# A change to a kernel

A Trainium2 kernel in Tile. Each change is traced through the code before it is run; then its result is given, and at the end why.

## The inputs

From the reference program:

~~~python
D_MODEL = 1024
BATCH = 1
SEQ = 256
DEPTH = 1
MEM_LEN = 256
CHUNK = 64
ML_HEADS = 4
ML_DV = D_MODEL // ML_HEADS
ML_DQK = ML_DV // 2
ML_QK_W = ML_HEADS * ML_DQK
ML_V_W = ML_HEADS * ML_DV
GDN_DK = 128
GDN_DV = 128
GDN_QK_HEADS = D_MODEL // GDN_DK
GDN_V_HEADS = 2 * GDN_QK_HEADS
GDN_QK_W = GDN_QK_HEADS * GDN_DK
GDN_V_W = GDN_V_HEADS * GDN_DV
GDN_CONV_CH = 2 * GDN_QK_W + GDN_V_W
CONV_K = 4
XA_HEADS = 4
XA_DH = D_MODEL // XA_HEADS
N_EXPERTS = 32
TOP_K = 4
D_EXPERT = D_MODEL
SWIGLU_LIMIT = 7.0
SWIGLU_ALPHA = 1.702
MOE_BLOCK = 256
DN_ALPHA = (2 * DEPTH) ** 0.25
DN_BETA = (8 * DEPTH) ** -0.25
LN_EPS = 1e-5
RMS_EPS = 1e-6
IN_SPLITS = (ML_QK_W, ML_QK_W, ML_V_W, ML_V_W, 2 * ML_HEADS,
             GDN_CONV_CH, GDN_V_W, GDN_V_HEADS, GDN_V_HEADS, D_MODEL, D_MODEL)
IN_W = sum(IN_SPLITS)
kernel_name = 'hybrid_mlstm_gdn_xattn_moe_deepnorm'
~~~

The reference program's inputs, by name, type and shape:

~~~text
x: float32 [1, 256, 1024]
mem: float32 [1, 256, 1024]
ln_in_g: float32 [1024]
ln_in_b: float32 [1024]
w_in: float32 [1, 1024, 11304]
ml_gate_bias: float32 [1, 8]
ml_norm_g: float32 [1, 1024]
gdn_conv_w: float32 [1, 4, 4096]
gdn_a_log: float32 [1, 16]
gdn_dt_bias: float32 [1, 16]
gdn_norm_g: float32 [1, 128]
w_branch_ml: float32 [1, 1024, 1024]
w_branch_gdn: float32 [1, 2048, 1024]
w_mix_out: float32 [1, 1024, 1024]
ln1_g: float32 [1, 1024]
ln1_b: float32 [1, 1024]
xa_wq: float32 [1, 1024, 1024]
xa_wk: float32 [1, 1024, 1024]
xa_wv: float32 [1, 1024, 1024]
xa_wo: float32 [1, 1024, 1024]
ln2_g: float32 [1, 1024]
ln2_b: float32 [1, 1024]
w_router: float32 [1, 1024, 32]
b_router: float32 [1, 32]
w_gu: float32 [1, 32, 1024, 2048]
b_gu: float32 [1, 32, 2048]
w_dn: float32 [1, 32, 1024, 1024]
b_dn: float32 [1, 32, 1024]
ln3_g: float32 [1, 1024]
ln3_b: float32 [1, 1024]
~~~

## The kernel

This version passes the check below. Parts that the changes do not touch are left out, as marked.

~~~python
from contextlib import ExitStack
import concourse.bass as bass
import concourse.tile as tile
from concourse import mybir
from concourse._compat import with_exitstack
F32 = mybir.dt.float32
F32R = mybir.dt.float32r
BF16 = mybir.dt.bfloat16
I32 = mybir.dt.int32
U32 = mybir.dt.uint32
AF = mybir.ActivationFunctionType
OP = mybir.AluOpType
AX = mybir.AxisListType
PSUM = bass.MemoryType.PSUM
DRAM = bass.MemoryType.DRAM
S = 256
D = 1024
KT = 8
CH = 64
NCH = S // CH
HQ = 8
HV = 16
MH = 4
NE = 32
CAP = 64
ALPHA = 2.0 ** 0.25
NEG = -1.0e30
SPIN = (6, 5)
RING = 23
ORD = "qqqkqkkkvvvvvvvvmmmmmmmm"
JY = 2
FILL = ["", "", "g", "", "u", ""]
IY = 4
R1 = 9
GB = 2
GR = 0
GK = 1
KD = (1, 0, 1, 0, 1, 1, 0, 1)
KS = 10
DS = 6
LN1Y = 2
GM_PRE = 3
R0 = 2
LY = 3
LY0 = 2
LY1 = 1
RY = [1, 0, 1, 2, 1, 2]
LK = 2
# ... lines 49 to 51 left out
    def __init__(self, w2d, r0, c0, x, tm=False, first=True, last=True, evac=None, before=None, after=None):
        self.w2d, self.r0, self.c0, self.x, self.tm = w2d, r0, c0, x, tm
        self.first, self.last, self.evac, self.before, self.after = first, last, evac, before, after
        self.ps, self.half_evac = None, None
@with_exitstack
def tile_layer(ctx: ExitStack, tc: tile.TileContext, A, out, stop=None):
# ... lines 58 to 62 left out
    const = ctx.enter_context(tc.tile_pool(name="const", bufs=1))
    keep = ctx.enter_context(tc.tile_pool(name="keep", bufs=1))
    dram = ctx.enter_context(tc.tile_pool(name="dram", bufs=1, space=DRAM))
    pctx = ctx.enter_context(ExitStack())
    psum = pctx.enter_context(tc.tile_pool(name="psum", bufs=1, space=PSUM))
    sm = ctx.enter_context(tc.tile_pool(name="small", bufs=2))
    rctx = ctx.enter_context(ExitStack())
    wpool = rctx.enter_context(tc.tile_pool(name="wpool", bufs=1, side="right"))
    act1 = rctx.enter_context(tc.tile_pool(name="act1", bufs=6, side="right"))
    tctx = ctx.enter_context(ExitStack())
    TMP = [tctx.enter_context(tc.tile_pool(name="tmp", bufs=9, side="right"))]
    lctx = ctx.enter_context(ExitStack())
    act2 = lctx.enter_context(tc.tile_pool(name="act2", bufs=9))
    mk_pool = lctx.enter_context(tc.tile_pool(name="mix_small", bufs=1))
    def ps_proj(name):
        return psum.tile([128, 512], F32, name=name, tag="pp", bufs=3)
    def ps_misc(name):
        return psum.tile([128, 512], F32, name=name, tag="pt", bufs=5)
    def a1(shape, dt, name):
        return act1.tile(shape, dt, name=name, tag="a1")
    def a2(shape, dt, name):
        return act2.tile(shape, dt, name=name, tag="a2")
    def t2(shape, name, dt=F32):
        return TMP[-1].tile(shape, dt, name=name, tag="t2")
    def bcast_row(dst, ap1d):
        nc.gpsimd.dma_start(dst, bass.AP(tensor=ap1d.tensor, offset=ap1d.offset, ap=[[0, 128], [1, D]]))
    def dump(t):
        nc.sync.dma_start(out[0].rearrange("(t p) d -> p t d", p=128), t)
    blocks = []
    sides = []
    def load(b, by_cols=False):
        b.raw = wpool.tile([128, KT, 256], F32, name="w_raw", tag="w_raw", bufs=2)
        b.hi, b.lo = [], []
        for c in range(2 if by_cols else 0):
            cs = slice(c * 128, (c + 1) * 128)
            nc.sync.dma_start(b.raw[:, :, cs],
                              b.w2d[b.r0:b.r0 + D, b.c0 + c * 128:b.c0 + (c + 1) * 128].rearrange("(k p) c -> p k c", p=128))
        for kh in range(0 if by_cols else 2):
            r0 = b.r0 + kh * 512
            nc.sync.dma_start(b.raw[:, 4 * kh:4 * kh + 4],
                              b.w2d[r0:r0 + 512, b.c0:b.c0 + 256].rearrange("(k p) c -> p k c", p=128))
    def split_part(b, c):
        if b.tm:
            shape, raw = [128, 4, 256], b.raw[:, 4 * c:4 * c + 4]
        else:
            shape, raw = [128, KT, 128], b.raw[:, :, c * 128:(c + 1) * 128]
        sp = wpool.tile([128, 2] + shape[1:], F32R, name="w_sp", tag="w_sp", bufs=4)
        hi, lo = sp[:, 0], sp[:, 1]
        nc.scalar.copy(hi, raw)
        nc.vector.tensor_sub(lo, raw, hi)
        b.hi.append(hi)
        b.lo.append(lo)
# ... lines 115 to 135 left out
    def step_sides():
        for g in list(sides):
            try:
                next(g)
            except StopIteration:
                sides.remove(g)
    def drain(g):
        if g in sides:
            for _ in g:
                pass
            sides.remove(g)
    def spawn(g):
        sides.append(g)
        try:
            next(g)
        except StopIteration:
            sides.remove(g)
        return g
    def run_blocks(seq, ahead=()):
        full = list(seq) + list(ahead)
        def get(i):
            return full[i] if i < len(full) else None
# ... lines 158 to 184 left out
    def evac_now(gen):
        for _ in gen:
            pass
    ident = const.tile([128, 128], F32, name="ident")
    imj = mk_pool.tile([128, 128], F32, name="imj")
    nc.gpsimd.iota(imj, pattern=[[1, 128]], base=0, channel_multiplier=-1, allow_small_or_imprecise_dtypes=True)
    nc.vector.tensor_scalar(ident, imj, 0.0, None, op0=OP.is_equal)
    ones = const.tile([128, 128], F32, name="ones")
    nc.vector.memset(ones, 1.0)
    eps_ln = const.tile([128, 1], F32, name="eps_ln")
    nc.vector.memset(eps_ln, 1e-5)
    tri = const.tile([128, 128], BF16, name="tri")
    nc.gpsimd.tensor_scalar(tri, imj, 0.0, None, op0=OP.is_gt)
    ones_b = const.tile([128, 128], BF16, name="ones_b")
    nc.gpsimd.memset(ones_b, 1.0)
    eps_rms = const.tile([128, 1], F32, name="eps_rms")
# ... lines 201 to 204 left out
    hres = keep.tile([128, 2, D], F32, name="hres")
    def affine_col(dst, src, g, b, on_act):
        if on_act:
            nc.scalar.activation(dst, src, AF.Identity, bias=b, scale=g)
        else:
            nc.vector.tensor_scalar(dst, src, g, b, op0=OP.mult, op1=OP.add)
# ... lines 211 to 226 left out
    def gen_affine(gb, g, b, n):
        bcast_row(gb[:, 0], g)
        bcast_row(gb[:, 1], b)
        for _ in range(n):
            yield
        for t in range(2):
            yield
            nc.vector.tensor_mul(hres[:, t], hres[:, t], gb[:, 0])
            yield
            nc.vector.tensor_add(hres[:, t], hres[:, t], gb[:, 1])
    def small_params():
        P = {}
# ... lines 239 to 241 left out
        rb = P["rb"] = mk_pool.tile([128, 2], F32, name="rb")
        nc.gpsimd.memset(rb, 0.0)
        def col(dst, ap, off, n, step):
            nc.gpsimd.dma_start(dst, bass.AP(tensor=ap.tensor, offset=ap.offset + off, ap=[[step, n], [1, 1]]))
# ... lines 246 to 250 left out
        P["smif"] = mk_pool.tile([128, KT, 8], F32, name="smif")
        P["sgab"] = mk_pool.tile([128, KT, 32], F32, name="sgab")
# ... lines 253 to 260 left out
    P = small_params()
# ... lines 262 to 265 left out
    mask128 = mk_pool.tile([128, 128], F32, name="mask128")
    nc.vector.tensor_scalar(mask128, imj, 0.0, NEG, op0=OP.is_lt, op1=OP.mult)
    mask_t = mk_pool.tile([128, CH], F32, name="mask_t")
    mask_n = mk_pool.tile([128, CH], F32, name="mask_n")
# ... lines 270 to 273 left out
    sel_m = mk_pool.tile([32 + MH, MH, 128], F32R, name="sel_m")
    sel_t = a2([48, HQ * 128 + S], F32R, "sel_p")
    sel_p = sel_t[:, :HQ * 128].rearrange("r (h a j) -> r h a j", h=HQ, a=2)
    r16 = mk_pool.tile([16, 2, HQ], F32, name="r16")
    nc.vector.tensor_copy(r16, ident[:16, :16].rearrange("r (p h) -> r p h", p=2))
    rst = mk_pool.tile([96, 2, 3, HQ], F32, name="rst")
# ... lines 280 to 282 left out
    sgn = mk_pool.tile([128, 1], F32, name="sgn")
# ... lines 284 to 296 left out
    kT_d = dram.tile([128, KT * S], F32, name="kT_d")
    memT_d = dram.tile([2, 128, KT * S], F32R, name="memT_d")
    C = {}
    def gen_ln_in():
        st = sm.tile([128, 2, 2, 6], F32, name="ln_st0")
        mv = sm.tile([128, 2, 4], F32, name="ln_mv0")
# ... lines 303 to 316 left out
        gbc = mk_pool.tile([128, 16], F32, name="gbc_in")
# ... lines 318 to 323 left out
    def ev_xk(u):
        def f(ps):
            nc.scalar.copy(kT_sp[:, 2 * u:2 * u + 2], ps)
            if u == 3:
                for i, m in enumerate((memT_hi, memT_lo)):
                    nc.gpsimd.dma_start(memT_d[i], m.rearrange("p k t -> p (k t)"))
                nc.gpsimd.dma_start(kT_d, kT_sp.rearrange("p k t -> p (k t)"))
            return
            yield
        return f
    def gen_rows0():
        fac = C["fac"] = mk_pool.tile([128, 1], F32, name="fac")
# ... lines 336 to 348 left out
        cw = C["cw"] = mk_pool.tile([128, 4, 32], F32, name="cw")
        nc.vector.tensor_copy(cw, pv[:, 0:128].rearrange("p (j t) -> p j t", j=4))
        ng = C["ng"] = mk_pool.tile([128, 9], F32, name="ng")
# ... lines 352 to 354 left out
    def gen_rows():
        rb, fac = P["rb"], C["fac"]
        ps = ps_misc("ps_small")
# ... lines 358 to 361 left out
        stack = C["stack"] = mk_pool.tile([96, S], F32, name="stack")
        nc.vector.memset(stack, 0.0)
        L = slice(64, 112)
        R = a2([128, 8, S], F32, "row_tmp")
# ... lines 366 to 406 left out
        gcol = C["gcol"] = mk_pool.tile([128, NCH, 3, HQ], F32, name="gcol")
        nc.vector.tensor_copy(gcol, pg)
        edec = C["edec"] = mk_pool.tile([128, NCH, HQ], F32, name="edec")
        nc.vector.tensor_sub(edec, gcol[:, :, 2], gcol[:, :, 0])
        nc.scalar.activation(edec, edec, AF.Exp)
        egam = C["egam"] = mk_pool.tile([128, NCH, HQ], F32, name="egam")
# ... lines 413 to 420 left out
        mcs = C["mcs"] = mk_pool.tile([32 + MH, S], F32R, name="mcs")
# ... lines 422 to 437 left out
        egt = C["egt"] = mk_pool.tile([128, NCH, HV], F32, name="egt")
        nc.scalar.activation(egt, pe1, AF.Exp)
        mflo = C["mflo"] = mk_pool.tile([128, 2, MH], F32, name="mflo")
        nc.scalar.activation(mflo, pc[:, :, 1], AF.Exp, scale=-1.0)
        mcol = C["mcol"] = mk_pool.tile([128, 2, MH], F32, name="mcol")
# ... lines 443 to 466 left out
    kq, vP, kdt = [], [], []
    ss = mk_pool.tile([128, NCH, 16], F32, name="ss")
    one_col = mk_pool.tile([128, 63], F32, name="one_col")
    nc.gpsimd.memset(one_col, 0.0)
    nc.gpsimd.memset(one_col[:, 31:32], 1.0)
    ss_sel = mk_pool.tile([64, 8, 2], F32, name="ss_sel")
# ... lines 473 to 476 left out
    b2 = mk_pool.tile([128, NCH, HQ], F32, name="b2")
    begam = mk_pool.tile([128, NCH, HQ], F32, name="begam")
    rbeta = mk_pool.tile([128, NCH, HQ], F32, name="rbeta")
    def conv_taps(ps, ch0):
        cw = C["cw"]
        y = t2([128, 2, S], "cv_y")
        for c in range(2):
            nc.scalar.activation(y[:, c], ps[:, c], AF.Copy, scale=cw[:, 3, ch0 + c:ch0 + c + 1])
        for j in range(1, 4):
            for c in range(2):
                nc.vector.scalar_tensor_tensor(y[:, c, j:], ps[:, c, :S - j], cw[:, 3 - j, ch0 + c:ch0 + c + 1],
                                               y[:, c, j:], op0=OP.mult, op1=OP.add)
        return y
# ... lines 490 to 537 left out
    def gen_kk():
        e_t, e_n, gcol = C["e_t"], C["e_n"], C["gcol"]
        yield
        t = sm.tile([128, NCH, HQ], F32, name="b2_t")
# ... lines 542 to 559 left out
    def gen_inv():
        a_n = C["e_n"]
        an2 = a_n.rearrange("p h c j -> p (h c) j")
        a_d = dram.tile([4, 32, 32, 32], F32, name="a_d")
# ... lines 564 to 586 left out
        xt_d = dram.tile([4, 32, 32, 32], F32, name="xt_d")
        x_d = dram.tile([2, 32, 32, 32], F32, name="x_d")
# ... lines 589 to 640 left out
    oss = mk_pool.tile([128, NCH, HQ], F32, name="oss")
    def gen_scan():
# ... lines 643 to 646 left out
        for c in range(NCH):
            V = {}
            def key_state(g):
                gs = slice(4 * g, 4 * g + 4)
                p = ps_misc("ps_ks").rearrange("p (h d) -> p h d", h=4)
                for k in range(4):
                    for par in range(2):
                        nc.tensor.matmul(p[par * 64:par * 64 + 64, k], kq[g][:, k, c, 0], st[:, 4 * g + k, par],
                                         start=True, stop=True)
                t1 = t2([128, 4, 128], "sc_t")
                nc.vector.tensor_mul(t1, p, begam[:, c, gs][:, :, None].to_broadcast([128, 4, 128]))
                nc.vector.tensor_sub(vP[g][:, :, c], vP[g][:, :, c], t1)
            def solve(g):
# ... lines 660 to 665 left out
                V[g] = t2([128, 4, 128], "vn")
                nc.scalar.copy(V[g], p)
                if c:
                    p = ps_misc("ps_qs").rearrange("p (h d) -> p h d", h=4)
                    for k in range(4):
                        for par in range(2):
                            nc.tensor.matmul(p[par * 64:par * 64 + 64, k], kq[g][:, k, c, 1], st[:, 4 * g + k, par],
                                             start=True, stop=True)
                    nc.vector.tensor_mul(vP[g][:, :, c], p, egam[:, c, gs][:, :, None].to_broadcast([128, 4, 128]))
# ... lines 675 to 719 left out
        t = sm.tile([128, NCH, HQ], F32, name="os_t")
# ... lines 721 to 735 left out
    M = {}
    def ev_mqk(u):
        def f(ps):
            if "qk" not in M:
                M["qk"] = a1([128, 2, MH, S], F32, "mqk")
            nc.scalar.activation(M["qk"][:, u // 2, 2 * (u % 2):2 * (u % 2) + 2], ps, AF.Copy,
                                 scale=1.0 if u < 2 else 128.0 ** -0.5)
            return
            yield
        return f
    def ev_mv(u):
        def f(ps):
            if "v" not in M:
                M["v"] = a1([128, 2, MH, 256], F32, "mvt")
            nc.scalar.copy(M["v"][:, :, u], ps)
            return
            yield
        return f
    def gen_mlstm():
        mqk, mvt, mc, mcol, mflo = M["qk"], M["v"], C["mcs"], C["mcol"], C["mflo"]
        hm = M["h"] = a1([128, 2, D], F32, "hm")
        v4 = mk_pool.tile([128, 3, MH, 2], F32, name="ml_v")
        E = {}
# ... lines 759 to 805 left out
    def ev_gm(u):
        def f(ps):
            if "gm" not in M:
                M["gm"] = a1([128, KT, S], F32, "gm")
            nc.scalar.activation(M["gm"][:, 2 * u:2 * u + 2], ps, AF.Sigmoid)
            return
            yield
        return f
    def ev_mo(u):
        def f(ps):
            drain(M["gen"])
            if "hT" not in M:
                M["hT"] = (a1([128, KT, S], F32R, "hmT_hi"), a1([128, KT, S], F32R, "hmT_lo"))
            hi, lo = M["hT"]
# ... lines 820 to 831 left out
            ks = slice(2 * u, 2 * u + 2)
            nc.scalar.copy(hi[:, ks], sg)
            nc.vector.tensor_sub(lo[:, ks], sg, hi[:, ks])
        return f
    def ev_yml(u):
        def f(ps):
            m = M["gm"][:, 2 * u:2 * u + 2]
            nc.vector.tensor_mul(m, m, ps)
            return
            yield
        return f
    og = []
    def ev_gz(u):
        def f(ps):
            drain(C["scan"])
            if len(og) <= u // 4:
                og.append((a2([128, KT, S], F32R, f"og_hi{u // 4}"), a2([128, KT, S], F32R, f"og_lo{u // 4}")))
            sg = t2([128, 2, S], "gate_s")
            nc.scalar.activation(sg, ps, AF.Silu)
            hi, lo = og[u // 4]
            ks = slice(2 * (u % 4), 2 * (u % 4) + 2)
            nc.vector.tensor_mul(sg, sg, C["oT"][u // 4][:, ks])
            yield
            nc.scalar.copy(hi[:, ks], sg)
            nc.vector.tensor_sub(lo[:, ks], sg, hi[:, ks])
        return f
    mT = []
    def ev_gg(u):
        def f(ps):
            if "gg" not in M:
                M["gg"] = a1([128, 4, 2, S], F32, "gg")
            nc.scalar.activation(M["gg"][:, u], ps, AF.Sigmoid)
            return
            yield
        return f
    def ev_yg(u):
        def f(ps):
            if not mT:
                mT.extend([a1([128, KT, S], F32R, "mT_hi"), a1([128, KT, S], F32R, "mT_lo")])
            sg = M["gg"][:, u]
            ks = slice(2 * u, 2 * u + 2)
            for c in range(2):
                nc.vector.tensor_mul(sg[:, c], sg[:, c], ps[c])
            nc.vector.tensor_add(sg, sg, M["gm"][:, ks])
            nc.scalar.copy(mT[0][:, ks], sg)
            nc.vector.tensor_sub(mT[1][:, ks], sg, mT[0][:, ks])
            return
            yield
        return f
    LN = {}
    def ev_res(which, u):
        def f(ps, t=slice(0, 2)):
            if which not in LN:
                LN[which] = (sm.tile([128, 2, 4, 6], F32, name=f"ln_st{which}"), sm.tile([128, 2, 4], F32, name=f"ln_mv{which}"))
            cs = slice(u * 256, (u + 1) * 256)
            nc.vector.scalar_tensor_tensor(hres[:, t, cs], hres[:, t, cs], ALPHA, ps, op0=OP.mult, op1=OP.add)
            for i in (range(2) if isinstance(t, slice) else [t]):
                nc.vector.bn_stats(LN[which][0][:, i, u], hres[:, i, cs])
            return
            yield
        return f
    def ev_norm(which):
        def f(ps, t):
            for _ in ev_res(which, 3)(ps, t):
                pass
            st, mv = LN[which]
            nc.vector.bn_aggr(mv[:, t, 0:2], st[:, t])
            nc.scalar.activation(mv[:, t, 2:3], mv[:, t, 1:2], AF.Sqrt, bias=eps_ln)
            nc.vector.reciprocal(mv[:, t, 3:4], mv[:, t, 2:3])
            nc.vector.tensor_scalar(hres[:, t], hres[:, t], mv[:, t, 0:1], mv[:, t, 3:4], op0=OP.subtract, op1=OP.mult)
        return f
# ... lines 903 to 911 left out
    for b in ORD:
        conv.append({"q": q_b, "k": k_b, "v": v_b, "m": side_m}[b].pop(0))
    gm_b = [Block(w_in, 0, GM0 + u * 256, xh, evac=ev_gm(u)) for u in range(4)]
    ph2 = gm_b[:GM_PRE] + [Block(w_in, 0, MO0 + u * 256, xh, evac=ev_mo(u)) for u in range(4)] + gm_b[GM_PRE:]
# ... lines 916 to 919 left out
    for u in range(4):
        br.append(Block(wbg, 0, u * 256, None, last=False))
        br.append(Block(wbg, 1024, u * 256, None, first=False, evac=ev_yg(u)))
    mix = [Block(A["w_mix_out"][0], 0, u * 256, None, tm=True, evac=ev_res(1, u) if u < 3 else None) for u in range(4)]
    mix[3].half_evac = ev_norm(1)
# ... lines 925 to 929 left out
    def spin(n):
        for _ in range(n):
            nc.tensor.matmul(idle[:, :128], ident, ident, start=True, stop=True)
# ... lines 933 to 938 left out
    for i, ps in enumerate(trs):
        ks = slice(2 * i, 2 * i + 2)
        nc.scalar.copy(memT_hi[:, ks], ps)
        nc.vector.tensor_sub(memT_lo[:, ks], ps, memT_hi[:, ks])
        if i == 1:
# ... lines 944 to 949 left out
    def start_kk():
        def g():
            yield from gen_kk()
            yield from gen_inv()
            while C.get("v_done", 0) < HQ:
                yield
            yield from gen_scan()
        C["scan"] = spawn(g())
    conv[KS].before = start_kk
    def start_decay():
        spawn(gen_decay())
    conv[DS].before = start_decay
    run_blocks(conv, ph2[:2])
    for g in list(sides):
        if g is not C["scan"]:
            drain(g)
    M["gen"] = spawn(gen_mlstm())
    run_blocks(ph2, yml[:2])
    for g in list(sides):
        if g is not C["scan"]:
            drain(g)
    for b in yml:
# ... lines 972 to 975 left out
    run_blocks(gz, br[:2])
    for g in list(sides):
        drain(g)
    for u in range(4):
        br[2 * u].x = og[0]
        br[2 * u + 1].x = og[1]
    run_blocks(br, mix[:2])
    for g in list(sides):
        drain(g)
    for b in mix:
        b.x = mT
    XA = {}
    def load_mem2():
        for i in range(2):
            XA["m"] = XA.get("m", ()) + (a1([128, KT, S], F32R, f"memT2_{i}"),)
            nc.gpsimd.dma_start(XA["m"][i].rearrange("p k t -> p (k t)"), memT_d[i])
# ... lines 992 to 995 left out
    run_blocks(mix, xv_b[:2])
    for g in list(sides):
        drain(g)
    for b in xv_b:
# ... lines 1000 to 1002 left out
    TMP.append(rctx.enter_context(tc.tile_pool(name="tmp2", bufs=6, side="right", reuse_waits="tile")))
    late = ctx.enter_context(tc.tile_pool(name="late", bufs=1, reuse_waits="tile"))
    ring1 = ctx.enter_context(tc.tile_pool(name="ring1", bufs=R1, reuse_waits="tile"))
    xctx = ctx.enter_context(ExitStack())
    xa2 = xctx.enter_context(tc.tile_pool(name="xa2", bufs=3, reuse_waits="tile"))
    def ax(shape, dt, name):
        return xa2.tile(shape, dt, name=name, tag="ax")
    W = {"n": 0, "pool2": None, "t": {}}
    LOADS = [(0, i) for i in range(8)]
    for e in range(1, NE + 1):
        LOADS += [(e, i) for i in range(8) if e < NE] + [(e - 1, i) for i in range(8, 12)]
    def load_expert_tile():
        n = W["n"]
        if n >= NE * 12:
            return
        W["n"] += 1
        e, i = LOADS[n]
        r = n if n < RING - 1 else (list(range(8)) + [RING - 1] + list(range(8, RING - 1)))[(n - RING + 1) % RING]
        if r < R1:
            w = ring1.tile([128, 2 * D], F32, name="ew1", tag="ew1")
        elif r < R1 + 6:
            w = a1([128, 2 * D], F32, "ew2")
        elif r < R1 + 8:
            w = wpool.tile([128, 2 * D], F32, name="ew3", tag="w_raw", bufs=2)
        elif r < R1 + 12:
            w = wpool.tile([128, 2 * D], F32, name="ew4", tag="w_sp", bufs=4)
        else:
            w = W["pool2"].tile([128, 2 * D], F32, name="ew5", tag="ew5")
        if i < 8:
            nc.sync.dma_start(w, A["w_gu"][0, e, i * 128:(i + 1) * 128, :])
        else:
            k = i - 8
            for q in range(2) if n == NE * 12 - 1 else [slice(0, 2)]:
                nc.sync.dma_start(w.rearrange("p (k c) -> p k c", k=2)[:, q],
                                  A["w_dn"][0, e, k * 256:(k + 1) * 256, :].rearrange("(p k) c -> p k c", k=2)[:, q])
        W["t"][e, i] = w
    gbr = late.tile([32, 128], F32, name="gbr")
    for i, nm in enumerate(("ln1_g", "ln1_b", "ln2_g", "ln2_b")):
        nc.gpsimd.dma_start(gbr[8 * i:8 * i + 8], A[nm].rearrange("o (k p) -> (o k) p", p=128))
    gbc = late.tile([128, 32], F32, name="gbc")
    wr = late.tile([128, KT, NE], F32, name="wr")
    nc.gpsimd.dma_start(wr, A["w_router"][0].rearrange("(k p) e -> p k e", p=128))
    br = late.tile([1, NE], F32, name="br")
    nc.gpsimd.dma_start(br, A["b_router"])
    bgu = late.tile([128, 512], F32, name="bgu")
    for g in range(4):
        nc.gpsimd.dma_start(bgu[g * 32:(g + 1) * 32], A["b_gu"][0, :, g * 512:(g + 1) * 512])
    bdn = late.tile([128, 512], F32, name="bdn")
# ... lines 1051 to 1053 left out
    io32 = late.tile([128, NE], F32, name="io32")
    nc.gpsimd.iota(io32, pattern=[[1, NE]], base=0, channel_multiplier=0, allow_small_or_imprecise_dtypes=True)
    io64 = late.tile([128, CAP], F32, name="io64")
    nc.gpsimd.iota(io64, pattern=[[1, CAP]], base=1, channel_multiplier=0, allow_small_or_imprecise_dtypes=True)
    def affine2(dst, src, k, on_act):
        affine_col(dst, src, gbc[:, 16 + k:17 + k], gbc[:, 24 + k:25 + k], on_act)
    def gen_ln1():
        pg2 = ps_misc("ps_g2")
        nc.tensor.transpose(pg2[:, :32], gbr, ident[:32, :32])
        nc.vector.tensor_copy(gbc, pg2[:, :32])
        hi = XA["h_hi"] = a1([128, KT, S], F32R, "h1T_hi")
        lo = XA["h_lo"] = a1([128, KT, S], F32R, "h1T_lo")
        for _ in range(LN1Y):
            yield
        yield from transpose_split(hres, hi, lo, gbc)
        kT = XA["kT"] = a1([128, KT, S], F32, "kT")
        nc.gpsimd.dma_start(kT.rearrange("p k t -> p (k t)"), kT_d)
        yield from gen_affine(ax([128, 2, D], F32, "ln1_gb"), A["ln1_g"], A["ln1_b"], 6)
    RT = {}
    def gen_router():
# ... lines 1074 to 1077 left out
        rb = RT["b"] = late.tile([128, 1], F32, name="rbias")
        nc.vector.memset(rb, 0.0)
        nc.vector.tensor_copy(rb[:NE], pb[:NE, 0:1])
        id4 = RT["id4"] = late.tile([128, NE], F32, name="id4")
        nc.vector.tensor_reduce(id4, ident.rearrange("p (g e) -> p e g", g=4), axis=AX.X, op=OP.add)
        RT["w"] = wr
        nc.vector.tensor_mul(wr, wr, gbc[:, 16:24][:, :, None].to_broadcast([128, KT, NE]))
        yield
        dg = RT["dg"] = [t2([128, 4, 128], "diag") for _ in range(2)]
        for k in range(KT):
            nc.vector.tensor_scalar(dg[k // 4][:, k % 4], ident, gbc[:, 16 + k:17 + k], ALPHA, op0=OP.mult, op1=OP.mult)
            if k % 2:
                yield
    def ev_xv(u):
        def f(ps):
            if "v" not in XA:
                XA["v"] = a1([128, 2, D], F32, "xv")
            nc.scalar.copy(XA["v"][:, :, u * 256:(u + 1) * 256], ps)
            return
            yield
        return f
    def attention(hd, q):
        kT = XA["kT"]
        if "o" not in XA:
            XA["o"] = (ax([128, KT, S], F32R, "xoT_hi"), ax([128, KT, S], F32R, "xoT_lo"))
        pss = ps_misc("ps_xs").rearrange("p (t m) -> p t m", t=2)
        pb = t2([128, 2, S], "x_p")
        v4 = sm.tile([128, 2, 4], F32, name="x_v")
# ... lines 1106 to 1120 left out
        pT = t2([128, 2, S], "x_pT")
        nc.scalar.copy(pT, ppt)
        yield
        po = ps_misc("ps_xo").rearrange("p (d t) -> p d t", d=2)
# ... lines 1125 to 1128 left out
        ks = slice(2 * hd, 2 * hd + 2)
        nc.scalar.copy(XA["o"][0][:, ks], po)
        nc.vector.tensor_sub(XA["o"][1][:, ks], po, XA["o"][0][:, ks])
    def ev_xq(u):
        def f(ps):
            q = t2([128, 2, S], "x_q")
            nc.scalar.activation(q, ps, AF.Copy, scale=1.0 / 16.0)
            yield
            yield from attention(u, q)
        return f
# ... lines 1139 to 1141 left out
    def fetch(to):
        def f():
            if W["n"] < to:
                load_expert_tile()
        return f
    def fetch_all(to):
        def f():
            while W["n"] < to:
                load_expert_tile()
        return f
    for i, b in enumerate(xv_b[:3] + xq_b[:3] + xv_b[3:] + xq_b[3:]):
        b.before = fetch_all(min(2 * i + 2, i + 3, R1 - 1) if i < 7 else 2 + R1)
    g_ln1 = spawn(gen_ln1())
    att = xq_b[:3] + xv_b[3:] + xq_b[3:]
    run_blocks(xv_b[:3], att[:2])
    while "kT" not in XA:
        next(g_ln1)
    for b in xq_b:
# ... lines 1160 to 1164 left out
        b.ps = [(ps_proj if b is wo_b[0] else ps_misc)("ps_proj%d" % c)[:, :256] for c in range(2)]
    load(wo_b[2])
    fetch_all(4 + R1)()
    for c in range(2):
        split_part(wo_b[1], c)
# ... lines 1170 to 1172 left out
    load(wo_b[3])
    fetch_all(6 + R1)()
    half(wo_b[1], 0, range(6))
    step_sides()
    split_part(wo_b[2], 0)
    half(wo_b[1], 1, range(6))
    for g in list(sides):
        drain(g)
    wo_b[2].ps = [(ps_misc if c else ps_proj)("ps_proj%d" % c)[:, :256] for c in range(2)]
# ... lines 1182 to 1194 left out
    evac_now(ev_res(2, 2)(wo_b[2].ps[1], 1))
    wo_b[3].ps = [ps_proj("ps_proj%d" % c)[:, :256] for c in range(2)]
    half(wo_b[3], 0)
    ev_norm(2)(wo_b[3].ps[0], 0)
    half(wo_b[3], 1)
    fetch_all(12 + R1)()
    xctx.close()
    moe = ctx.enter_context(tc.tile_pool(name="moe", bufs=1, reuse_waits="tile"))
    W["pool2"] = ctx.enter_context(tc.tile_pool(name="ring4", bufs=RING - 12 - R1, reuse_waits="tile"))
    zT = W["pool2"].tile([128, KT, S], F32, name="zT", tag="ew5")
    fetch_all(RING - 1)()
    z = hres
    def to_zT(t, ps2):
        for kq in range(2):
            ps = ps2[kq].rearrange("p (k t) -> p k t", k=4)
            for k in range(4):
                kk = 4 * kq + k
                nc.tensor.transpose(ps[:, k], z[:, t, kk * 128:(kk + 1) * 128], ident)
            (nc.vector.tensor_copy if t and kq else nc.scalar.copy)(zT[:, 4 * kq:4 * kq + 4, t * 128:(t + 1) * 128], ps)
    def logits(t, ps):
        for k in range(KT):
            q = slice(k % 4 * NE, k % 4 * NE + NE)
            nc.tensor.matmul(ps[q, 0:128], RT["w"][:, k], zT[:, k, t * 128:(t + 1) * 128], start=k < 4, stop=k >= 4,
                             tile_position=(0, k % 4 * NE))
        row = t2([128, 128], "lg_r")
        nc.scalar.activation(row, ps[:, 0:128], AF.Identity, bias=RT["b"])
        LT.append(row)
    LT = []
    def logits_t(t, ps):
        nc.tensor.matmul(ps[:, 256:256 + NE], LT[t], RT["id4"], start=True, stop=True)
        return ps[:, 256:256 + NE]
    to_zT(0, [ps_misc("ps_zT") for _ in range(2)])
    ev_norm(2)(wo_b[3].ps[1], 1)
    pctx.close()
    psum = ctx.enter_context(tc.tile_pool(name="psum2", bufs=1, space=PSUM, reuse_waits="tile"))
    pacc = [[psum.tile([128, 512], F32, name=f"pacc{t}{n}") for n in range(2)] for t in range(2)]
    def ps_x(name):
        return psum.tile([128, 512], F32, name=name, tag="px", bufs=2)
    def ps_gu(name):
        return psum.tile([128, 512], F32, name=name, tag="pgu", bufs=2)
    top = moe.tile([128, 2, 8], F32, name="top")
    tix = moe.tile([128, 2, 8], U32, name="tix")
    oh4 = moe.tile([128, 2, 4, NE], F32, name="oh4")
    rtb = moe.tile([128, 2, NE], BF16, name="rtb")
    def residual(t, n):
        for k in range(4):
            nc.tensor.matmul(pacc[t][n][:, k * 128:(k + 1) * 128], zT[:, 4 * n + k, t * 128:(t + 1) * 128],
                             RT["dg"][n][:, k], start=k == 0, stop=False, skip_group_check=True)
    def gu_bias(e, i):
        w = ps_gu("ps_u" if i else "ps_g")
        for n in range(2):
            g = 2 * i + n
            nc.tensor.matmul(w[n * 64:n * 64 + 64],
                             ident[g * 32:(g + 1) * 32, g * 32 + e:g * 32 + e + 1].to_broadcast([NE, CAP]),
                             bgu[g * 32:(g + 1) * 32], start=True, stop=False,
                             tile_position=(g * 32, n * 64))
        return w
    gu0 = []
    BR = [mybir.EngineType.PE, mybir.EngineType.DVE, mybir.EngineType.Activation, mybir.EngineType.Pool, mybir.EngineType.SP]
    def fill(i):
        for c in FILL[i]:
            if c in "gu":
                gu0.append(gu_bias(0, "gu".index(c)))
            else:
                residual(*divmod(int(c), 2))
    pos = moe.tile([128, 2, NE], F32, name="pos")
    EB = 2
    XG = {}
    def selection(b, t):
        if b not in XG:
            XG[b] = (moe.tile([128, 2, EB, CAP], F32, name="oh"), moe.tile([128, KT, EB, CAP], F32, name="xg"), {})
        nc.vector.tensor_tensor(XG[b][0][:, t], io64[:, None, :].to_broadcast([128, EB, CAP]),
                                pos[:, t, b * EB:(b + 1) * EB][:, :, None].to_broadcast([128, EB, CAP]), op=OP.is_equal)
    def gathered(b, t, ks):
        oh, xg, ps = XG[b]
        for k in ks:
            if k // 4 not in ps:
                ps[k // 4] = ps_x("ps_xg").rearrange("p (k e) -> p k e", k=4)
            nc.tensor.matmul(ps[k // 4][:, k % 4], z[:, t, k * 128:(k + 1) * 128], oh[:, t].rearrange("p e s -> p (e s)"),
                             start=t == 0 and k % 4 == 0, stop=t == 1, skip_group_check=True)
        if t:
            for k in ks:
                affine2(xg[:, k].rearrange("p e s -> p (e s)"), ps[k // 4][:, k % 4], k, bool(k % 2))
    def gather(b):
        for t in range(2):
            selection(b, t)
        for kp in range(2):
            for t in range(2):
                gathered(b, t, range(4 * kp, 4 * kp + 4))
    pp = pacc[1][1][:, :3 * NE].rearrange("p (t e) -> p t e", t=3)
    def choose(t, lg):
        nc.vector.max(top[:, t], lg)
        nc.vector.max_index(tix[:, t], top[:, t], lg)
        nc.vector.tensor_tensor(oh4[:, t], io32[:, None, :].to_broadcast([128, 4, NE]),
                                tix[:, t, 0:4][:, :, None].to_broadcast([128, 4, NE]), op=OP.is_equal)
        with nc.allow_low_precision("counts of 0 and 1"):
            nc.vector.tensor_reduce(rtb[:, t], oh4[:, t].rearrange("p k e -> p e k"), axis=AX.X, op=OP.add)
    def slots(t):
        nc.tensor.matmul(pp[:, t], tri, rtb[:, t], start=not t, stop=True, skip_group_check=True)
        nc.vector.scalar_tensor_tensor(pos[:, t], pp[:, t], 1.0, rtb[:, t], op0=OP.add, op1=OP.mult)
        selection(0, t)
    lgp = ps_x("ps_lg")
# ... lines 1297 to 1306 left out
    fill(2)
    nc.tensor.matmul(pp[:, 1], ones_b, rtb[:, 0], start=True, stop=False, skip_group_check=True)
    if GB == 0:
        gathered(0, 0, range(4, 8))
# ... lines 1311 to 1319 left out
    def gather_rest():
        if GB == 3:
            gathered(0, 0, range(4, 8))
        gathered(0, 1, range(4, 8))
        for t in range(2):
            nc.tensor.matmul(pp[:, 2], ones_b, rtb[:, t], start=not t, stop=bool(t), skip_group_check=True)
        nc.scalar.copy(cnt, pp[:, 2])
    cnt = moe.tile([128, NE], F32, name="cnt")
    if GR < 0:
        gather_rest()
    w4 = moe.tile([128, 2, 4], F32, name="w4")
    wsum = moe.tile([128, 2, 2], F32, name="wsum")
    gate = moe.tile([128, 2, NE], F32, name="gate")
    ov = moe.tile([128, NE], F32, name="ov")
    zr32 = moe.tile([128, NE], F32, name="zr32")
    rank = moe.tile([128, NE], F32, name="rank")
    nov = moe.tile([1, 1], I32, name="nov")
    gov = moe.tile([128, 2, NE], F32, name="gov")
    def gates():
        nc.vector.tensor_tensor(w4, top[:, :, 0:4], top[:, :, 0:1].to_broadcast([128, 2, 4]), op=OP.subtract)
        nc.scalar.activation(w4, w4, AF.Exp)
        nc.vector.tensor_reduce(wsum[:, :, 0], w4, axis=AX.X, op=OP.add)
        nc.vector.reciprocal(wsum[:, :, 1], wsum[:, :, 0])
        nc.vector.tensor_mul(w4, w4, wsum[:, :, 1:2].to_broadcast([128, 2, 4]))
        for t in range(2):
            nc.vector.tensor_mul(oh4[:, t], oh4[:, t], w4[:, t][:, :, None].to_broadcast([128, 4, NE]))
        nc.vector.tensor_reduce(gate, oh4.rearrange("p t k e -> p t e k"), axis=AX.X, op=OP.add)
        nc.vector.tensor_scalar(ov, cnt, float(CAP), None, op0=OP.is_gt)
        nc.vector.memset(zr32, 0.0)
        nc.vector.tensor_tensor_scan(rank, zr32, ov, 0.0, op0=OP.add, op1=OP.add)
        nc.vector.tensor_copy(nov, rank[0:1, NE - 1:NE])
        nc.vector.scalar_tensor_tensor(gov, pos, float(CAP), gate, op0=OP.is_gt, op1=OP.mult)
    def gates_transposed():
        pgt = ps_x("ps_gT")
        gT = t2([128, S], "gT")
        g2 = t2([128, 2, 2, 64], "g2")
        nc.vector.memset(g2, ALPHA)
        nc.vector.tensor_copy(g2[:, :, :, 0:NE], gate[:, :, None, :].to_broadcast([128, 2, 2, NE]))
        for t in range(2):
            nc.tensor.transpose(pgt[:, t * 128:(t + 1) * 128], g2[:, t].rearrange("p a e -> p (a e)"), ident)
        nc.vector.tensor_copy(gT, pgt[:, :S])
        return gT
    def swiglu(pg, pu, own=None):
        g, sg, u = own or [t2([128, 512], "sw_" + c) for c in "gsu"]
        nc.vector.tensor_scalar(g, pg, 7.0, None, op0=OP.min)
        nc.scalar.activation(sg, g, AF.Sigmoid, scale=1.702)
        nc.vector.tensor_scalar(u, pu, 7.0, -7.0, op0=OP.min, op1=OP.max)
        nc.vector.scalar_tensor_tensor(g, u, 1.0, g, op0=OP.add, op1=OP.mult)
        nc.vector.tensor_mul(g, g, sg)
        return g
    def combine(e, ct, y, ts=range(2)):
        for t in ts:
            for n in range(2):
                q = slice(n * 64, n * 64 + 64)
                nc.tensor.matmul(pacc[t][n], ct[q, t * 128:(t + 1) * 128], y[q], start=False, stop=e == NE - 1,
                                 skip_group_check=True)
    gbl = gbr[0:16]
    st3 = moe.tile([128, 2, 2, 6], F32, name="ln_st3")
    mv3 = moe.tile([128, 2, 2], F32, name="ln_mv3")
    sd3 = moe.tile([128, 2], F32, name="ln_sd3")
    nb3 = moe.tile([128, 1], F32, name="ln_nb3")
    def last_norm(gb3, yo):
        def stats(t, n):
            nc.vector.bn_stats(st3[:, t, n], pacc[t][n])
            if n:
                nc.vector.bn_aggr(mv3[:, t], st3[:, t])
                nc.scalar.activation(sd3[:, t:t + 1], mv3[:, t, 1:2], AF.Sqrt, bias=eps_ln)
        def scaled(t, n):
            ns = slice(n * 512, (n + 1) * 512)
            nc.vector.scalar_tensor_tensor(yo[:, t, ns], pacc[t][n], mv3[:, t, 0:1], gb3[:, 0, ns],
                                           op0=OP.subtract, op1=OP.mult)
        def shifted(t, n):
            ns = slice(n * 512, (n + 1) * 512)
            nc.vector.scalar_tensor_tensor(yo[:, t, ns], yo[:, t, ns], sd3[:, t:t + 1], gb3[:, 1, ns],
                                           op0=OP.mult, op1=OP.add)
        def store(t, n):
            ns = slice(n * 512, (n + 1) * 512)
            nc.sync.dma_start(out[0, t * 128:(t + 1) * 128, ns], yo[:, t, ns])
# ... lines 1398 to 1402 left out
        v = yo[:, 0, 0:512]
        nc.scalar.activation(v, pacc[0][0], AF.Identity, bias=nb3, scale=sd3[:, 0:1])
        nc.gpsimd.tensor_mul(v, v, gb3[:, 0, 0:512])
        nc.gpsimd.tensor_add(v, v, gb3[:, 1, 0:512])
# ... lines 1407 to 1416 left out
    def overflow(n_ov, cur, ovt, brow, ovw, ovx):
        hT, aT = ovt[:, 0], ovt[:, 1]
        sel = moe.tile([128, NE], F32, name="ov_sel")
        gc = moe.tile([128, 4], F32, name="ov_gc")
        scr = moe.tile([128, NE], F32, name="ov_scr")
        eid = moe.tile([1, 1], I32, name="ov_eid")
        with tc.If(n_ov > 0, preferred_fallthrough_block=True, label="ov"), tc.For_i(0, n_ov, 1):
# ... lines 1424 to 1433 left out
            for t in range(2):
# ... lines 1435 to 1440 left out
                for j in range(2):
# ... lines 1442 to 1455 left out
                    for b in range(4):
                        nc.tensor.transpose(pa[:, b * 128:(b + 1) * 128], a[:, b * 128:(b + 1) * 128], ident)
                    nc.scalar.copy(aT[:, 4 * j:4 * j + 4].rearrange("p b s -> p (b s)"), pa)
                py = [ps_gu("ov_y0"), ps_gu("ov_y1")]
                for k in range(KT):
# ... lines 1461 to 1465 left out
                for n in range(2):
                    ysb = ovx[:, 2 + n]
                    nc.scalar.activation(ysb, py[n], AF.Copy, scale=gc[:, t:t + 1])
                    nc.vector.tensor_add(pacc[t][n], pacc[t][n], ysb)
    def front(e):
        oh, xg = XG[e // EB][:2]
# ... lines 1472 to 1474 left out
        def gated():
            for t in range(2):
                nc.vector.tensor_scalar(og[:, t], oh[:, t, ei:ei + 1].to_broadcast([128, 2, CAP]),
                                        gate[:, t, e:e + 1], None, op0=OP.mult)
# ... lines 1479 to 1481 left out
        for k in range(KT):
            for w, c0 in ((pg, 0), (pu, D)):
                for n in range(2):
                    nc.tensor.matmul(w[n * 64:n * 64 + 64], xg[:, k, ei], wt[e, k][:, c0 + n * 512:c0 + (n + 1) * 512],
                                     start=False, stop=k == KT - 1)
            if e == 0:
                if k == GR:
                    gather_rest()
                if k == GK:
                    gates()
                    gated()
            if e == 0 and k == 4:
                gT = gates_transposed()
        if e == 0:
            for t in range(2):
                for n in range(2):
                    if str(2 * t + n) not in "".join(FILL):
                        residual(t, n)
        a = swiglu(pg, pu)
        if e == 0:
            for t in range(2):
                for n in range(2):
                    q = slice(n * 64, n * 64 + 33)
                    nc.tensor.matmul(pacc[t][n], gT[q, t * 128:(t + 1) * 128], bdn[q], start=False, stop=False,
                                     skip_group_check=True)
        return a, og
    def turn(a):
        pa = ps_x("ps_aT")
        av = a.rearrange("p (h q j) -> p h j q", h=2, j=2)
        for b in range(4):
            nc.tensor.transpose(pa[:, b * 128:(b + 1) * 128], av[:, b // 2, b % 2], ident)
        aT = t2([128, 4, 2, CAP], "aT")
        nc.scalar.copy(aT.rearrange("p b n s -> p (b n s)"), pa)
        return aT
    def scatter(og):
        pc = ps_x("ps_ct")
        for t in range(2):
            nc.tensor.transpose(pc[:, t * 128:(t + 1) * 128], og[:, t].rearrange("p a s -> p (a s)"), ident)
        ct = t2([128, S], "ct")
        nc.vector.tensor_copy(ct, pc[:, :S])
        return ct
    def down(e, aT, py, ks=range(KT)):
        wt = W["t"]
        for k in ks:
            wd = wt[e, 8 + k // 2].rearrange("p (k c) -> p k c", k=2)[:, k % 2]
            for n in range(2):
                nc.tensor.matmul(py[n * 64:n * 64 + 64], aT[:, k % 4, k // 4], wd[:, n * 512:(n + 1) * 512],
                                 start=k == 0, stop=k == KT - 1)
    def rows_out(py, last=False):
        y = t2([128, 512], "y")
        nc.scalar.copy(y[:, :256] if last else y, py[:, :256] if last else py)
        if last:
            nc.vector.tensor_copy(y[:, 256:], py[:, 256:])
        return y
    aT = ct = None
    for e in range(NE):
        while W["n"] < min(NE * 12, 12 * e + 8 + RING - (e == 0)):
            load_expert_tile()
        if e == NE // 2:
            n_ov = nc.values_load(nov[0:1, 0:1], min_val=0, max_val=NE)
            cur = moe.tile([128, 1], F32, name="cur")
            nc.vector.memset(cur, 1.0)
        if e == NE - 4:
            for i, (nm, q) in enumerate((("ln3_g", 8), ("ln3_b", 4), ("ln3_b", 4))):
                row = A[nm].rearrange("o (k p) -> (o k) p", p=128)
                nc.sync.dma_start(gbl[8 * min(i, 1) + 4 * max(i - 1, 0):][:q], row[4 * max(i - 1, 0):][:q])
        if e == NE - 1:
            break
# ... lines 1550 to 1559 left out
        ct = scatter(og)
        if e % EB == EB - 1 and e + 1 < NE:
            gather(e // EB + 1)
    gb3 = W["pool2"].tile([128, 2, D], F32, name="ln3_gb", tag="ew5")
    for i in range(4):
        pb = ps_x("ps_gb")
        for k in range(4):
            r = 4 * i + k
            nc.tensor.matmul(pb[:, k * 128:(k + 1) * 128], ident[0:16, r:r + 1].to_broadcast([16, 128]), gbl,
                             start=True, stop=True)
        nc.scalar.copy(gb3[:, i // 2, (i % 2) * 512:(i % 2 + 1) * 512], pb)
    def old_w(shape, name):
        return wpool.tile(shape, F32, name=name, tag="w_sp", bufs=4)
# ... lines 1573 to 1579 left out
    py = ps_x("ps_y")
# ... lines 1581 to 1584 left out
    py = ps_x("ps_y")
# ... lines 1586 to 1589 left out
    yo = wpool.tile([128, 2, D], F32, name="yo", tag="w_raw", bufs=2)
    last_norm(gb3, yo)
_INS = ['x', 'mem', 'ln_in_g', 'ln_in_b', 'w_in', 'ml_gate_bias', 'ml_norm_g', 'gdn_conv_w', 'gdn_a_log',
# ... lines 1593 to 1595 left out
def kernel(**inputs):
# ... lines 1597 to 1603 left out
    for name in _INS:
        a = _np.ascontiguousarray(inputs[name])
        arrays[f"in_{name}_dram"] = a
        aps[name] = nc.dram_tensor(f"in_{name}_dram", a.shape, _mybir.dt.from_np(a.dtype), kind="ExternalInput").ap()
    out = nc.dram_tensor("out_0_dram", (1, S, D), _mybir.dt.from_np(_np.dtype("float32")), kind="ExternalOutput").ap()
# ... lines 1609 to 1613 left out
~~~

## The check

Each version is built for the chip and then run in the instruction-level simulator with its race detector on. The run must end, and the outputs must be finite and agree with the reference within bounds. A version can fail by a data race, a semaphore race, a deadlock, NaN or inf, wrong values, a read of memory that it has not written, or a refusal by the build. The simulator fills memory that was never written with NaN and refuses most reads of bytes that still belong to an earlier tile. Tile gives a tile its slot at its first write; tiles of one tag take their slots in the order in which the code first writes them, while other ready work may be reordered; a deadlock over slots is found when the kernel is built.

## Change 1, to the kernel above

~~~diff
--- before.py
+++ after.py
@@ -1017,7 +1017,7 @@
             return
         W["n"] += 1
         e, i = LOADS[n]
-        r = n if n < RING - 1 else (list(range(8)) + [RING - 1] + list(range(8, RING - 1)))[(n - RING + 1) % RING]
+        r = n % RING
         if r < R1:
             w = ring1.tile([128, 2 * D], F32, name="ew1", tag="ew1")
         elif r < R1 + 6:
@@ -1201,22 +1201,27 @@
     xctx.close()
     moe = ctx.enter_context(tc.tile_pool(name="moe", bufs=1, reuse_waits="tile"))
     W["pool2"] = ctx.enter_context(tc.tile_pool(name="ring4", bufs=RING - 12 - R1, reuse_waits="tile"))
-    zT = W["pool2"].tile([128, KT, S], F32, name="zT", tag="ew5")
-    fetch_all(RING - 1)()
+    fetch_all(RING)()
     z = hres
+    top = moe.tile([128, 2, 8], F32, name="top")
+    tix = moe.tile([128, 2, 8], U32, name="tix")
+    oh4 = moe.tile([128, 2, 4, NE], F32, name="oh4")
+    rtb = moe.tile([128, 2, NE], BF16, name="rtb")
+    zT = [[], []]
     def to_zT(t, ps2):
         for kq in range(2):
+            zT[t].append(t2([128, 4, 128], "zT"))
             ps = ps2[kq].rearrange("p (k t) -> p k t", k=4)
             for k in range(4):
                 kk = 4 * kq + k
                 nc.tensor.transpose(ps[:, k], z[:, t, kk * 128:(kk + 1) * 128], ident)
-            (nc.vector.tensor_copy if t and kq else nc.scalar.copy)(zT[:, 4 * kq:4 * kq + 4, t * 128:(t + 1) * 128], ps)
+            (nc.vector.tensor_copy if t and kq else nc.scalar.copy)(zT[t][kq], ps)
     def logits(t, ps):
         for k in range(KT):
             q = slice(k % 4 * NE, k % 4 * NE + NE)
-            nc.tensor.matmul(ps[q, 0:128], RT["w"][:, k], zT[:, k, t * 128:(t + 1) * 128], start=k < 4, stop=k >= 4,
+            nc.tensor.matmul(ps[q, 0:128], RT["w"][:, k], zT[t][k // 4][:, k % 4], start=k < 4, stop=k >= 4,
                              tile_position=(0, k % 4 * NE))
-        row = t2([128, 128], "lg_r")
+        row = oh4[:, t].rearrange("p k e -> p (k e)")
         nc.scalar.activation(row, ps[:, 0:128], AF.Identity, bias=RT["b"])
         LT.append(row)
     LT = []
@@ -1232,13 +1237,9 @@
         return psum.tile([128, 512], F32, name=name, tag="px", bufs=2)
     def ps_gu(name):
         return psum.tile([128, 512], F32, name=name, tag="pgu", bufs=2)
-    top = moe.tile([128, 2, 8], F32, name="top")
-    tix = moe.tile([128, 2, 8], U32, name="tix")
-    oh4 = moe.tile([128, 2, 4, NE], F32, name="oh4")
-    rtb = moe.tile([128, 2, NE], BF16, name="rtb")
     def residual(t, n):
         for k in range(4):
-            nc.tensor.matmul(pacc[t][n][:, k * 128:(k + 1) * 128], zT[:, 4 * n + k, t * 128:(t + 1) * 128],
+            nc.tensor.matmul(pacc[t][n][:, k * 128:(k + 1) * 128], zT[t][n][:, k],
                              RT["dg"][n][:, k], start=k == 0, stop=False, skip_group_check=True)
     def gu_bias(e, i):
         w = ps_gu("ps_u" if i else "ps_g")
@@ -1535,7 +1536,7 @@
         return y
     aT = ct = None
     for e in range(NE):
-        while W["n"] < min(NE * 12, 12 * e + 8 + RING - (e == 0)):
+        while W["n"] < min(NE * 12, 12 * e + 8 + RING):
             load_expert_tile()
         if e == NE // 2:
             n_ov = nc.values_load(nov[0:1, 0:1], min_val=0, max_val=NE)
~~~

### Trace

1. The hunks in diff order.
   - (a) `load_expert_tile`: `r = n % RING`, touching tags ew1 (9 slots), a1 (6), w_raw (2), w_sp (4) and ew5 (2).
   - (b) `zT` leaves ew5. It becomes four `t2([128, 4, 128], "zT")` tiles in tmp2, a pool of 6 slots. `fetch_all(RING)` brings the loads to 23 tiles. `top`, `tix`, `oh4` and `rtb` are created earlier. `to_zT` and `logits` index `zT[t][kq]`, and `row` becomes a view of `oh4[:, t]`.
   - (c) The four `moe.tile` lines are removed from their old place.
   - (d) `residual` reads `zT[t][n][:, k]`.
   - (e) The load target loses `- (e == 0)`.

2. Ring size. R1 = 9, so the tags give 9 + 6 + 2 + 4 + `bufs=RING - 12 - R1` = 2, which makes 23 = RING. With n = 0..22, r = n: n = 21 and 22 go to ew5, whose two slots no longer hold `zT`. In the old order n = 22 had index 0, so r = 0. The remaining loads keep their residue for r = 8..21 (old n = 38 and new n = 38 both give r = 15). Only r = 0..7 and r = 22 shift.

3. Does the larger target at e = 0 ask for a slot that never frees?
   - At e = 0 the bound is 31. Loads n = 23..30 take r = 0..7, the slots of (0,0)..(0,7), which `front(0)` reads. The old code had n = 22..29 on the same eight slots. `front(0)` needs only n = 0..7 and biases, so these loads wait without blocking it.
   - At e = 1 the bound is 43: n = 31..42 wait for tiles 8..19, which are (1,0..7) and (0,8..11). `front(1)` and `down(0)` consume those, and all were loaded earlier.
   - In general tile n waits for tile n - 23, whose consumer never needs a tile as late as n. For example, `front(2)` reads n = 20..27, which wait at most on tile 4. No cycle.

4. The ring's end. n = 383 gives 383 - 368 = 15, a w_raw slot, holding (31,11). The other w_raw slot holds n = 361 = (30,5), read by `front(30)`, so `yo` takes that one. The last ew5 tiles are n = 366 and 367, which are (29,10) and (29,11), released by `down(29)`. `gb3` finds a slot. The users of `old_w` are partly left out; w_sp keeps the same n as before, since r = 17..20 did not shift.

5. Shapes of `zT`. `to_zT` copies `ps` [128, 4, 128] into a [128, 4, 128] F32 tile (2 KiB, the slot size `[128, 512]` F32 already sets). `logits` at k = 0, 3, 4, 7 reads `zT[t][0][:, 0]`, `[0][:, 3]`, `[1][:, 0]`, `[1][:, 3]`, the same 128 by 128 blocks as before. `residual(t, n)` uses block 4n + k with `dg[n][:, k]`, also as before. `zT[t].append` runs once per (t, kq), and each `to_zT(t)` call must precede the `logits(t)` of the same t. The call for t = 0 is printed; the call for t = 1 lies in left-out lines.

6. `row` in `oh4`. `oh4[:, t]` is [4, 32] per partition, contiguous, and flattens to [128, 128] F32. The ScalarE activation writes SBUF and the matmul reads it as the stationary operand, both legal. Later `choose` overwrites `oh4[:, t]` with the one-hots.
   - Could it overwrite before `logits_t(t)` has read? `choose(t, lg)` takes the logits that matmul produces. Its write of `oh4[:, t]` also comes after `tix`, which depends on the same values. Tile orders the write after the read as well, since it is one tile.
   - t = 0 and t = 1 occupy different columns. Every byte of `oh4` that `gates` reads comes from `choose`. Closed.

7. Earlier use of `oh4`'s memory. `moe` opens after `xctx.close()`, so its bytes may have been `xoT_hi`, `xoT_lo` or `ln1_gb`. The first write is now the `row` activation rather than the one-hot. The last readers of those tiles are the `wo_b` matmuls and the affine on hres. `row` descends from hres after `ev_norm(2)`, which needs those results, and the pool carries its waits per tile. No stale bytes and no cycle.

8. The t2 slots, the main suspicion. Before `front(0)` the live tiles are `dg[0]`, `dg[1]` and `zT` 00, 01, 10, 11: 6 of 6. `FILL = ["", "", "g", "", "u", ""]` holds no digit, so every `residual` runs in `front(0)` after the k loop. At k == 4 `gates_transposed` creates `g2` (first written by `nc.vector.memset(g2, ALPHA)`) and `gT`. In code order `g2` therefore asks for a slot while all six are held by tiles whose last readers, the `residual` matmuls, come later. The old version had `lg_r` twice, already released, instead of the four `zT`. Is this a deadlock at build?

9. What do the residual matmuls depend on?
   - They need `zT[t][n]` and `dg[n]`, already written, and `pacc[t][n]`.
   - `pacc[1][1]` holds `pp`, whose last reader is `nc.scalar.copy(cnt, pp[:, 2])` in `gather_rest` at k == GR = 0, along with the `slots` reads. All of these come before k == 4.
   - None needs `g2`, `gT`, a t2 slot or a px slot. The k = 4..7 matmuls need weights and `xg`, whose affines were issued in `gather_rest`.
   - So while `g2`'s memset lacks a slot, the two transposes into `pgt` are not ready. PE work that is ready, namely k = 4..7 and then `residual(0,0)` to `(1,1)`, may be scheduled past them.
   - `residual(0,0)` frees zT00, which gives `g2` its slot. `residual(0,1)` frees zT01 for `gT`. Then `swiglu`'s three tiles follow.
   - The order of first writes within the tag (`g2`, `gT`, then `sw_*`) holds. The wait is on later-written readers, exactly the shape of step 3, where loads issued before `front(0)` wait for its reads.

10. If `og` (its allocation is left out) is also a t2 tile, it is written at k == 1, ahead of `g2`. `residual` does not read it, so it waits the same way and the same matmuls free it a slot.

11. After the reorder: the `gT` by `bdn` matmuls write `pacc[t][n]` after `residual` on the same tile, so the `start=k == 0` write still comes first. `pgt` sits in its own px bank. The six attention-time slots are free before `zT`, since hres for `zT` depends on `wo_b`, which depends on attention.

12. Weighing. Indices, ring and aliasing close. The riskiest access is the first write of `g2` with tmp2 full; it closes because `residual` depends on nothing behind `g2`, provided the scheduler passes blocked work. What remains is unseen lines around the router that might take a t2 slot or fix the order. The forecast is a pass.

Verdict before the run: it passes the check (chance of passing: 77 in 100).

### Result

The version deadlocked.

~~~text
DeadlockException: Deadlock detected!
Tile ohg_6730 (needed by I-6763, InstTensorScalarPtr from kernel.py::1478) is waiting for a slot of tag 't2' of pool 'tmp2' (bufs=6); all of that tag's slots are held by diag_6474, diag_6475, zT_6597, zT_6603, zT_6636, zT_6642.
Tile ew1_6724 (needed by I-6725, InstDMACopy from kernel.py::1036) is waiting for a slot of tag 'ew1' (without tag= or offset=, a tile's tag is its name) of pool 'ring1' (bufs=9); all of that tag's slots are held by ew1_5871, ew1_5931, ew1_6011, ew1_6189, ew1_6714, ew1_6716, ew1_6718, ew1_6720, ew1_6722.
If the tiles on a line above must be live at the same time, raise bufs= for their tag or give some of them another tag.
  line 1610, in kernel: with _tile.TileContext(nc) as tc:
~~~

## Trying a fix

`ohg`, first written at line 1478 in `gated()` at k == 1, finds tmp2's six slots held by two `diag` and four `zT` tiles. Their last readers, the `residual` matmuls, stand after the k loop. At k == 4 the `pgt` transposes need `g2`, which queues behind `ohg` for a slot. On `ring1`, five new loads (n = 23..27) have slots and n = 28 waits for n = 5, so the reads of k = 0..4 ended and k = 5 did not: TensorE stopped at those transposes. Step 9 let `residual` pass them; the run shows that it does not. Moving `zT` to t2 set this off. A repair must issue all four `residual` calls before `gated()`. At k == 1 `pp` is finished, because `cnt` is copied at k == 0, so `pacc[1][1]` is free too.

~~~diff
--- before.py
+++ after.py
@@ -1490,13 +1490,12 @@
                     gather_rest()
                 if k == GK:
+                    for t in range(2):
+                        for n in range(2):
+                            if str(2 * t + n) not in "".join(FILL):
+                                residual(t, n)
                     gates()
                     gated()
             if e == 0 and k == 4:
                 gT = gates_transposed()
-        if e == 0:
-            for t in range(2):
-                for n in range(2):
-                    if str(2 * t + n) not in "".join(FILL):
-                        residual(t, n)
         a = swiglu(pg, pu)
         if e == 0:
~~~

The `residual` matmuls now precede every instruction that waits for a t2 slot, and they free all six. `ohg`, `g2`, `gT` and the three `swiglu` tiles then need at most six. `residual(1, 1)` waits only for reads of `pp` issued by k == 0, and the `bdn` matmuls still come later. The remaining risk is a second fault in later ring turns or in left-out lines, which the deadlock may have hidden. A pass is likely. Chance of passing: 87 in 100.

The patched version passed the check.

The run confirms that issuing the four `residual` calls before `gated()` removes the deadlock; the patched version was not run on a chip. That TensorE stopped at the transposes is inferred from the granted loads, not printed by the tool. The patch cures the fault for the check and keeps the whole change. It gives up some freedom: the `front(0)` matmuls from k = 2 on now stand behind `residual(1, 1)`, which waits for the reads of `pp`. The sentence above that a repair must issue all four calls before `gated()` is too strong. By the count of slots, `residual(0, 0)` before `gated()` gives `ohg` its slot, and for the other three calls it would be enough to stand before `gates_transposed()`; that order was not run.

## Why change 1 failed

The rule is that of the check: tiles of one tag take their slots in the order of their first writes. That other ready work may be reordered does not bring a later reader forward in this kernel: under `tc.manual_schedule()` each engine issues its instructions in the order written. Before the change `zT` lay in ew5, so the two `diag` tiles were the only long-lived tiles in `tmp2` here; the `lg_r` rows were spent, and slots were left for `ohg`, `g2` and `gT`.

On a chip. The build stops while the instructions are being ordered, so no program exists and nothing reaches a chip.

The trace in hindsight. Step 9 went wrong: "PE work that is ready, namely k = 4..7 and then `residual(0,0)` to `(1,1)`, may be scheduled past them." Reordering was taken as permitted, but under `tc.manual_schedule()` TensorE's work keeps its written order. The comparison with step 3 does not hold. There the waiting loads sit on `nc.sync` and the readers on TensorE. Here the transposes that wait for `g2` stand on TensorE itself, in front of the residuals.

Step 8 had the count right, 6 of 6, but named `g2` as the first to ask. Step 10 raised `og` and dismissed it by the same argument. Step 12 rested on it too when it said that the first write of `g2` closes because `residual` depends on nothing behind `g2`: the residuals stand behind the transposes in the order of TensorE's work. Printed order was enough to show the danger: `gated()` and `gates_transposed()` both precede the readers that release the pool. The patched version needs no such reordering.

The ring numbers of steps 2 to 4 recount correctly. The ew1 wait is a consequence of the stalled TensorE work.

To carry over. When a change moves long-lived tiles into a shared tag, count the tiles live at each later first write in code order. If the tag is full and the readers that free it are written later, behind dependent work on the same engine, the scheduler does not bring them forward under `tc.manual_schedule()`.
